# Start-up phase and first Strassen unit: product order, operand preparation, transpose banks, ada rows and engine assignment

A Trainium2 kernel in Tile, reviewed for correctness before it was run.

## The reference

~~~python
import jax, jax.numpy as jnp
from jax import lax
import numpy as np
D_MODEL = 1024
BATCH = 1
SEQ = 1024
DEPTH = 1
DEC_BATCH = 1
DEC_SEQ = 64
PAST_LEN = 1024
CHUNK = 64
EPS = 1e-6
N_BRANCH = 3
POOL_WINDOWS = (2, 4, 8, 16)
POOL_GROUPS = 4
POOL_GW = D_MODEL // 8
D_A = POOL_GROUPS * POOL_GW
POOL_HIST = 16 - 1
SGU_LEN = 128
SGU_GROUPS = 4
D_B = D_MODEL // 2
SGU_GW = D_B // SGU_GROUPS
GLA_HEADS = 4
GLA_DK = D_MODEL // 2 // GLA_HEADS
GLA_DV = D_MODEL // GLA_HEADS
D_CK = GLA_HEADS * GLA_DK
D_CV = GLA_HEADS * GLA_DV
GLA_RANK = 16
GLA_NORMALIZER = 16.0
GLA_BLOCK = CHUNK // 4
SPLIT_SIZES = (D_A, D_A, D_B, D_B, D_B, D_CK, D_CK, D_CV, D_CV, GLA_RANK, N_BRANCH * D_MODEL)
D_IN = 2 * D_A + 3 * D_B + 2 * D_CK + 2 * D_CV + GLA_RANK + N_BRANCH * D_MODEL
kernel_name = "hybrid_pool_sgu_gla_streaming_step"
def rmsnorm(x, g):
    xf = x.astype(jnp.float32)
    y = xf * lax.rsqrt(jnp.mean(xf * xf, axis=-1, keepdims=True) + EPS)
    return (y * g.astype(jnp.float32)).astype(x.dtype)
def layernorm(x, g):
    xf = x.astype(jnp.float32)
    mu = jnp.mean(xf, axis=-1, keepdims=True)
    xc = xf - mu
    y = xc * lax.rsqrt(jnp.mean(xc * xc, axis=-1, keepdims=True) + EPS)
    return (y * g.astype(jnp.float32)).astype(x.dtype)
def split_cols(z):
    idx = [int(i) for i in np.cumsum(SPLIT_SIZES)[:-1]]
    return jnp.split(z, idx, axis=-1)
def ada_modulation(c, w, b):
    mod = (jax.nn.silu(c) @ w + b)[:, None, :]
    shift, scale, gate = jnp.split(mod, 3, axis=-1)
    return shift, scale, gate
def pool_mixer(a, hist, pos0, pool_w, pool_scale):
    B, T, _ = a.shape
    full = jnp.concatenate([hist, a], axis=1)
    ff = full.astype(jnp.float32)
    cs = jnp.concatenate([jnp.zeros((B, 1, D_A), jnp.float32), jnp.cumsum(ff, axis=1)], axis=1)
    end = cs[:, POOL_HIST + 1:]
    pos = pos0 + jnp.arange(T)
    means = []
    for gi, w in enumerate(POOL_WINDOWS):
        sl = slice(gi * POOL_GW, (gi + 1) * POOL_GW)
        start = cs[:, POOL_HIST + 1 - w: POOL_HIST + 1 - w + T, sl]
        cnt = jnp.minimum(w, pos + 1).astype(jnp.float32)[None, :, None]
        means.append((end[..., sl] - start) / cnt)
    d = (jnp.concatenate(means, axis=-1) - ff[:, POOL_HIST:]).astype(a.dtype)
    d = d.reshape(B, T, POOL_GROUPS, POOL_GW)
    y = jnp.einsum('btgc,gcd->btgd', d, pool_w).reshape(B, T, D_A) * pool_scale
    new_hist = full[:, -POOL_HIST:]
    return y, new_hist
def sgu_mixer(u, v, norm_g, w_s, b_s):
    B, T, _ = v.shape
    L = min(T, SGU_LEN)
    nc = T // L
    vn = layernorm(v, norm_g)
    vr = vn.reshape(B, nc, L, SGU_GROUPS, SGU_GW)
    wm = jnp.tril(w_s[:, :L, :L])
    bias = b_s[:, :L].T[None, None, :, :, None]
    s = jnp.einsum('gij,bnjgc->bnigc', wm, vr) + bias
    return u * s.reshape(B, T, D_B), vn
def gla_scan(q, k, v, log_a, s0):
    B, T = q.shape[0], q.shape[1]
    pad = (-T) % GLA_BLOCK
    padt = lambda t: jnp.pad(t.astype(jnp.float32), ((0, 0), (0, pad), (0, 0), (0, 0)))
    def to_blocks(t):
        Tp, H, X = t.shape[1], t.shape[2], t.shape[3]
        return t.reshape(B, Tp // GLA_BLOCK, GLA_BLOCK, H, X).transpose(1, 0, 3, 2, 4)
    qb, kb, vb, gb = (to_blocks(padt(t)) for t in (q, k, v, log_a))
    mask = jnp.tril(jnp.ones((GLA_BLOCK, GLA_BLOCK), bool))[:, :, None]
    def step(S, inp):
        qi, ki, vi, gi = inp
        bc = jnp.cumsum(gi, axis=2)
        diff = bc[:, :, :, None, :] - bc[:, :, None, :, :]
        decay = jnp.where(mask, jnp.exp(jnp.where(mask, diff, 0.0)), 0.0)
        att = jnp.einsum('bhid,bhjd,bhijd->bhij', qi, ki, decay)
        o = jnp.einsum('bhij,bhjv->bhiv', att, vi) + jnp.einsum('bhid,bhdv->bhiv', qi * jnp.exp(bc), S)
        blast = bc[:, :, -1]
        kdec = ki * jnp.exp(blast[:, :, None, :] - bc)
        S = jnp.exp(blast)[..., None] * S + jnp.einsum('bhjd,bhjv->bhdv', kdec, vi)
        return S, o
    s_fin, ob = lax.scan(step, s0.astype(jnp.float32), (qb, kb, vb, gb))
    o = ob.transpose(1, 0, 3, 2, 4).reshape(B, T + pad, GLA_HEADS, GLA_DV)[:, :T]
    return o.astype(v.dtype), s_fin.astype(s0.dtype)
def mixer_layer(x, c, pool_hist, gla_state, pos0, lp):
    (ada_w, ada_b, pre_g, post_g, w_in, pool_w, pool_scale, sgu_g, sgu_w, sgu_b,
     wa2, ba, gla_g, w_oa, w_ob, w_oc, w_out) = lp
    B, T, _ = x.shape
    shift, scale, gate = ada_modulation(c, ada_w, ada_b)
    h = rmsnorm(x, pre_g) * (1.0 + scale) + shift
    z = h @ w_in
    a, g_a, u, v_b, g_b, q, k, v_c, g_c, z_lr, g_m = split_cols(z)
    y_a, new_hist = pool_mixer(a, pool_hist, pos0, pool_w, pool_scale)
    y_a = y_a * jax.nn.silu(g_a)
    y_b, v_rows = sgu_mixer(u, v_b, sgu_g, sgu_w, sgu_b)
    y_b = y_b * jax.nn.silu(g_b)
    log_a = jax.nn.log_sigmoid((z_lr @ wa2 + ba).astype(jnp.float32)) / GLA_NORMALIZER
    heads = lambda t, d: t.reshape(B, T, GLA_HEADS, d)
    o, new_state = gla_scan(heads(q, GLA_DK) * (GLA_DK ** -0.5), heads(k, GLA_DK),
                            heads(v_c, GLA_DV), heads(log_a, GLA_DK), gla_state)
    y_c = rmsnorm(o, gla_g).reshape(B, T, D_CV) * jax.nn.silu(g_c)
    gm = jax.nn.sigmoid(g_m)
    m = (gm[..., :D_MODEL] * (y_a @ w_oa)
         + gm[..., D_MODEL:2 * D_MODEL] * (y_b @ w_ob)
         + gm[..., 2 * D_MODEL:] * (y_c @ w_oc))
    out = m @ w_out
    x = x + gate * rmsnorm(out, post_g)
    return x, new_hist, new_state, v_rows
def setup_inputs(seed: int = 0) -> dict:
    key = jax.random.key(seed)
    ks = jax.random.split(key, 26)
    nrm = lambda k, shape, s: jax.random.normal(k, shape, jnp.float32) * s
    D = D_MODEL
    return {
        "x_prompt": nrm(ks[0], (BATCH, SEQ, D), 1.0),
        "x_sample": nrm(ks[1], (DEC_BATCH, DEC_SEQ, D), 1.0),
        "state_pool": nrm(ks[2], (DEPTH, DEC_BATCH, POOL_HIST, D_A), 1.0),
        "state_gla": nrm(ks[3], (DEPTH, DEC_BATCH, GLA_HEADS, GLA_DK, GLA_DV), 1.0),
        "c_prompt": nrm(ks[4], (BATCH, D), 1.0),
        "c_sample": nrm(ks[5], (DEC_BATCH, D), 1.0),
        "ada_w": nrm(ks[6], (DEPTH, D, 3 * D), 0.3 * D ** -0.5),
        "ada_b": nrm(ks[7], (DEPTH, 3 * D), 0.1),
        "pre_norm_g": 1.0 + nrm(ks[8], (DEPTH, D), 0.05),
        "post_norm_g": 1.0 + nrm(ks[9], (DEPTH, D), 0.05),
        "w_in": nrm(ks[10], (DEPTH, D, D_IN), D ** -0.5),
        "pool_w": nrm(ks[11], (DEPTH, POOL_GROUPS, POOL_GW, POOL_GW), POOL_GW ** -0.5),
        "pool_scale": 1.0 + nrm(ks[12], (DEPTH, D_A), 0.1),
        "sgu_norm_g": 1.0 + nrm(ks[13], (DEPTH, D_B), 0.05),
        "sgu_w": nrm(ks[14], (DEPTH, SGU_GROUPS, SGU_LEN, SGU_LEN), SGU_LEN ** -0.5),
        "sgu_b": 1.0 + nrm(ks[15], (DEPTH, SGU_GROUPS, SGU_LEN), 0.1),
        "gla_wa2": nrm(ks[16], (DEPTH, GLA_RANK, D_CK), GLA_RANK ** -0.5),
        "gla_ba": nrm(ks[17], (DEPTH, D_CK), 0.1),
        "gla_norm_g": 1.0 + nrm(ks[18], (DEPTH, GLA_DV), 0.05),
        "w_oa": nrm(ks[19], (DEPTH, D_A, D), D_A ** -0.5),
        "w_ob": nrm(ks[20], (DEPTH, D_B, D), D_B ** -0.5),
        "w_oc": nrm(ks[21], (DEPTH, D_CV, D), D_CV ** -0.5),
        "w_out": nrm(ks[22], (DEPTH, D, D), D ** -0.5),
    }
def reference(x_prompt, x_sample, state_pool, state_gla, c_prompt, c_sample,
              ada_w, ada_b, pre_norm_g, post_norm_g, w_in, pool_w, pool_scale,
              sgu_norm_g, sgu_w, sgu_b, gla_wa2, gla_ba, gla_norm_g,
              w_oa, w_ob, w_oc, w_out):
    params = (ada_w, ada_b, pre_norm_g, post_norm_g, w_in, pool_w, pool_scale,
              sgu_norm_g, sgu_w, sgu_b, gla_wa2, gla_ba, gla_norm_g,
              w_oa, w_ob, w_oc, w_out)
    xp, xs = x_prompt, x_sample
    bp = xp.shape[0]
    pool_p, gla_p, pool_s, gla_s, sgu_s = [], [], [], [], []
    for l in range(DEPTH):
        lp = tuple(p[l] for p in params)
        hist0 = jnp.zeros((bp, POOL_HIST, D_A), xp.dtype)
        s0 = jnp.zeros((bp, GLA_HEADS, GLA_DK, GLA_DV), state_gla.dtype)
        xp, hp, sp, _ = mixer_layer(xp, c_prompt, hist0, s0, 0, lp)
        xs, hs, ss, vs = mixer_layer(xs, c_sample, state_pool[l], state_gla[l], PAST_LEN, lp)
        pool_p.append(hp)
        gla_p.append(sp)
        pool_s.append(hs)
        gla_s.append(ss)
        sgu_s.append(vs)
    new_pool_prompt = jnp.stack(pool_p)
    new_gla_prompt = jnp.stack(gla_p)
    new_pool_sample = jnp.stack(pool_s)
    new_gla_sample = jnp.stack(gla_s)
    new_sgu_v_sample = jnp.stack(sgu_s)
    return (xp, xs, new_pool_prompt, new_gla_prompt, new_pool_sample, new_gla_sample, new_sgu_v_sample)
_drawn_inputs = setup_inputs
def setup_inputs(seed=0):
    import zlib
    import numpy as np
    out = dict(_drawn_inputs(seed))
    spreads = {}
    factors = {'state_pool': 5.544,
     'post_norm_g': 5.346,
     'pool_scale': 5.594,
     'sgu_b': 5.31,
     'gla_norm_g': 8.0}
    for name, (base, spread) in spreads.items():
        noise = np.random.default_rng([zlib.crc32(name.encode()), seed]).standard_normal(out[name].shape)
        drawn = base * np.exp(spread * noise) if base else spread * noise
        out[name] = __import__('jax').numpy.asarray(drawn.astype(out[name].dtype))
    for name, factor in factors.items():
        out[name] = (out[name] * factor).astype(out[name].dtype)
    return out
~~~

## The kernel before

This version passed the check below.

Parts that the change does not touch are left out, as marked.

~~~python
from collections import deque
from contextlib import ExitStack
from itertools import cycle
import concourse.bass as bass
import concourse.tile as tile
from concourse import mybir
from concourse._compat import with_exitstack
F32 = mybir.dt.float32
F32R = mybir.dt.float32r
BF16 = mybir.dt.bfloat16
U8 = mybir.dt.uint8
AF = mybir.ActivationFunctionType
ALU = mybir.AluOpType
AX = mybir.AxisListType
PSUM = bass.MemoryType.PSUM
P = 128
D = 1024
KB = D // P
TH = 512
NS = 64
SH = NS // 2
PC = TH + SH
CH = PC // 2
EPS = 1e-6
HIST = 15
LEVELS = (64, 32, 16, 8, 4, 2, 1)
WINDOWS = (2, 4, 8, 16)
O_A, O_GA, O_U, O_VB, O_GB = 0, 512, 1024, 1536, 2048
O_Q, O_K, O_VC, O_GC, O_ZLR, O_GM = 2560, 3072, 3584, 4608, 5632, 5648
UC = 256
BLK = PC + 16
AHEAD = 400
LATER = 1
NH = 56
NX = 12
NRAW, NW = 4, 4
R1 = R2 = R3 = 0.44
ROLES = {
# ... lines 39 to 42 left out
QUARTERS = (((0, 0),), ((0, 1),), ((1, 0), (1, 1)), (), ((1, 1),), (), ((0, 1),))
PLAIN = ("B11", "B21")
PRODUCTS = ("B11", "T2", "T1", "B21", "T3", "T4", "B22")
H_PLACES = (
# ... lines 47 to 51 left out
NCF = P + 64 + P
NCM = 7 * 64 + 2 * P
class InOrder:
    def __init__(self, tc, eng, cur):
        self._tc, self._eng, self._cur, self._last = tc, eng, cur, None
    def __getattr__(self, name):
# ... lines 58 to 101 left out
):
# ... lines 103 to 108 left out
    cpool = ctx.enter_context(tc.tile_pool(name="cpool", bufs=1))
    mpool = ctx.enter_context(tc.tile_pool(name="mpool", bufs=1))
    bpool = ctx.enter_context(tc.tile_pool(name="bpool", bufs=1))
    dpool = ctx.enter_context(tc.tile_pool(name="dpool", bufs=1, space=bass.MemoryType.DRAM))
    wstack = ExitStack()
    wpool = wstack.enter_context(tc.tile_pool(name="wpool", bufs=1, side="right"))
    hpool = ctx.enter_context(tc.tile_pool(name="hpool", bufs=1))
    psum = ctx.enter_context(tc.tile_pool(name="psum", bufs=1, space=PSUM))
    first = ExitStack()
    c1pool = first.enter_context(tc.tile_pool(name="c1pool", bufs=1))
    serial = [0]
# ... lines 120 to 122 left out
    def const(shape, dt, name):
        return cpool.tile(shape, dt, name=name, tag=name, bufs=1)
    def const1(shape, dt, name, bufs=1):
        return c1pool.tile(shape, dt, name=nm(name), tag=name, bufs=bufs)
    def dram(shape, name):
        return dpool.tile(shape, F32, name=name, tag=name, bufs=1)
    def stage(name, dt):
        return bpool.tile([P, BLK], dt, name=nm(name), tag="s", bufs=9)
    def blk(name, dt=F32):
        return cur["blk"](name, dt)
    def xslot(i, dt=F32):
        return bpool.tile([P, PC], dt, name=nm("x"), tag=f"x{i}", bufs=1)
    def slot(i, dt=F32):
        return (hpool if i < NH else cur["more"]).tile([P, PC], dt, name=nm("h"), tag=f"h{i}", bufs=1)
    def wslot(i, dt=F32):
        return cur["most"].tile([P, PC], dt, name=nm("w"), tag=f"w{i}", bufs=1)
    def taker(places, make=slot):
        it = iter(places)
        held = []
        def take(name, dt=F32R):
            held.append(next(it))
            return make(held[-1], dt)
        take.held = held
        return take
    def ring(places, make=xslot):
        return taker(cycle(places), make)
    cur["blk"] = ring(range(NX))
    latest = {}
    def behind():
        es = ExitStack()
        for i in latest.values():
            es.enter_context(tc.issue_after(i.ins))
        return es
    def ahead():
        return tc.high_priority(AHEAD) if cur["ahead"] else behind()
    roles = {}
    def role(name, dt=F32):
        return roles[name](name, dt)[:, 0:TH]
    def small(n):
        return mpool.tile([P, 8], F32, name=nm("sm"), tag="small", bufs=14)
    def scratch():
        return mpool.tile([P, 512], BF16, name=nm("scr"), tag="scr", bufs=1)
    third = psum.tile([P, 2, 512], F32, name="third", tag="third", bufs=1)
    def apsum():
        return psum.tile([P, 512], F32, name=nm("aps"), tag="aps", bufs=2)
    pair_ps = [psum.tile([P, 2, 512], F32, name=f"sps{i}", tag=f"sps{i}", bufs=1) for i in range(2)]
    pair_turn = [0]
    def spsum():
        pair_turn[0] += 1
        return pair_ps[1 - pair_turn[0] % 2]
    def halves(ap):
        return ap.rearrange("p (c n) -> p c n", c=2)
    cf = const([P, NCF], F32, "cf")
    one = cf[:, 0:P]
    recip = cf[:, P : P + 64].rearrange("p (g w) -> p g w", g=4)
    ident = cf[:, P + 64 :]
    crows = blk("crows")[:16, 0:P]
    rows = blk("rows")[:46, 0:P]
    cols = const([P, 62], F32, "cols")
    def rows_in(*pairs):
        for dst, src in pairs:
            sp.dma_start(dst, src.rearrange("o (r c) -> (o r) c", c=P))
    rows_in((crows[0:8, :], c_prompt), (crows[8:16, :], c_sample))
    sp.dma_start(cf, cst_f32)
    nhalf = const([P, 8], F32, "nhalf")
    dve.memset(nhalf, -0.5)
    pscale = const([P, 4], F32, "pscale")
    glag = const([P, 2], F32, "glag")
    th_c = const([P, 16], F32, "th_c")
    ccv = const([P, 16], F32, "ccv")
    cc = const([P, KB, 4], F32, "cc")
    ccs = const([P, KB, 4], F32R, "ccs")
    pair = const([4, 2], F32, "pair")
    pool.memset(cc, 0.0)
    mod_a = const([P, KB, 2], F32, "mod_a")
    mod_b = const([P, KB, 2], F32, "mod_b")
    ada_col = cols[:, 0:24]
    preg_col = cols[:, 24:32]
    ba_col = cols[:, 42:46]
    def condition():
        ps = apsum()
        c = cols[:, 46:62]
        pe.transpose(ps[:, 0:16], crows, ident[0:16, 0:16])
        dve.tensor_copy(c, ps[:, 0:16])
        act.activation(th_c, c, AF.Tanh, scale=0.5)
        dve.scalar_tensor_tensor(ccv, th_c, 1.0, c, op0=ALU.add, op1=ALU.mult)
        dve.tensor_scalar(
            cc[:, :, 0:2], ccv.rearrange("p (s k) -> p k s", s=2), 0.5, None, op0=ALU.mult
        )
        dve.tensor_copy(ccs[:, :, 0:2], cc[:, :, 0:2])
        dve.tensor_sub(ccs[:, :, 2:4], cc[:, :, 0:2], ccs[:, :, 0:2].bitcast(F32))
        dve.tensor_add(pair, ident[0:4, 0:2], ident[0:4, 2:4])
    def columns_in():
        rows_in(
            (rows[0:24, :], ada_b),
            (rows[24:32, :], pre_norm_g),
            (rows[32:36, :], pool_scale),
            (rows[36:38, :], gla_norm_g),
            (rows[38:42, :], sgu_norm_g),
            (rows[42:46, :], gla_ba),
        )
    def columns():
        ps = apsum()
        pe.transpose(ps[:, 0:46], rows, ident[0:46, 0:46])
        dve.tensor_copy(cols[:, 0:46], ps[:, 0:46])
        dve.tensor_scalar(pscale, cols[:, 32:36], 0.5, None, op0=ALU.mult)
        dve.tensor_scalar(glag, cols[:, 36:38], 0.5 * P ** -0.5, None, op0=ALU.mult)
    def rstd_of(dst, ss, n, scale, rowsn=P):
        dve.tensor_scalar(dst[:rowsn, :n], ss, scale, EPS, op0=ALU.mult, op1=ALU.add)
        return pool.tensor_tensor(dst[:rowsn, :n], dst[:rowsn, :n], nhalf[:rowsn, :n], op=ALU.pow)
    z_q = [dram([P, 2 * PC], f"z_q{i}") for i in range(4)]
    z_k = [dram([P, 2 * PC], f"z_k{i}") for i in range(4)]
    z_bc = [dram([P, 2 * TH], f"z_bc{i}") for i in range(4)]
# ... lines 236 to 247 left out
    def put_later(dst, src):
        later.append([LATER, dst, src])
    def dma(dst, src):
        if cur.get("in order"):
            with tc.issue_after(latest[sp].ins) if sp in latest else ExitStack():
                latest[sp] = sp.dma_start(dst, src)
        else:
            sp.dma_start(dst, src)
    def tick(steps=1):
        for e in later:
            e[0] -= steps
        while later and later[0][0] <= 0:
            _, dst, src = later.pop(0)
            dma(dst, src)
    def store(dst, pc, t):
# ... lines 263 to 267 left out
    xs = []
    hx = taker(range(18))
    def x_load(*rows):
        for i in rows:
            m = NS if i == 8 else P
            xt = [hx("x", F32), hx("x", F32)]
            for j in range(2):
                sp.dma_start(xt[j][:m, 0:512], x_src(i)[:, j * 512 : (j + 1) * 512])
            xs.append((xt, m))
    def x_norm(tiles):
        for xt, m in tiles:
            ss = small(2)
            for j in range(2):
                latest[act] = act.activation(
                    scratch()[:m, :], xt[j][:m, 0:512], AF.Square, accum_out=ss[:m, j : j + 1]
                )
            r = small(1)
            dve.tensor_add(r[:m, 0:1], ss[:m, 0:1], ss[:m, 1:2])
            latest[pool] = rstd_of(r, r[:m, 0:1], 1, 1.0 / D, m)
            for j in range(2):
                (pool if j and len(tiles) == 1 else dve).tensor_scalar(
                    xt[j][:m, 0:512], xt[j][:m, 0:512], r[:m, 0:1], None, op0=ALU.mult
                )
    def split(src, dst, hi_eng, lo_eng):
        hi, lo = dst
        if hi_eng is act:
            latest[hi_eng] = act.copy(hi, src)
        else:
            latest[hi_eng] = hi_eng.tensor_copy(hi, src)
        latest[lo_eng] = lo_eng.tensor_sub(lo, src, hi.bitcast(F32))
    places = {n: [] for n in PRODUCTS}
    Hb = {n: [None] * 4 for n in PRODUCTS}
    def late(name, dt=F32):
        return const1([P, 512], dt, "late", 4)
    xst = late("xst").rearrange("p (k n) -> p k n", k=KB)
    def x_sample_t():
        xt = xs[0][0]
        ps = apsum()
        for k in range(KB):
            pe.transpose(
                ps[:, k * NS : (k + 1) * NS],
                xt[k // 4][:NS, (k % 4) * P : (k % 4 + 1) * P],
                ident[:NS, :NS],
            )
        act.copy(xst, ps.rearrange("p (k n) -> p k n", k=KB))
    xT = {}
    def x_transpose(k, p):
        ps = apsum() if k % 4 == 3 else spsum()[:, 0, :]
        for i in range(4):
            pe.transpose(
                ps[:, i * P : (i + 1) * P],
                xs[1 + 4 * p + i][0][k // 4][:, (k % 4) * P : (k % 4 + 1) * P],
                ident,
            )
        t = xT[k, p] = slot((42 + 2 * k + p) % NH)[:, 0:TH]
        if k % 2:
            latest[dve] = dve.tensor_copy(t, ps)
        else:
            latest[act] = act.copy(t, ps)
    def x_blocks(j):
        t = []
        for k in (2 * j, 2 * j + 1):
            tt = []
            for p in range(2):
                q = blk("t")[:, 0:PC]
                if k % 2 and p:
                    act.activation(
                        q[:, 0:TH], xT[k, p], AF.Identity,
                        scale=mod_a[:, k, 0:1], bias=mod_b[:, k, 0:1],
                    )
                else:
                    dve.tensor_scalar(
                        q[:, 0:TH], xT[k, p], mod_a[:, k, 0:1], mod_b[:, k, 0:1],
                        op0=ALU.mult, op1=ALU.add,
                    )
                act.activation(
                    q[:, TH:PC], xst[:, k, p * SH : (p + 1) * SH], AF.Identity,
                    scale=mod_a[:, k, 1:2], bias=mod_b[:, k, 1:2],
                )
                tt.append(q)
            t.append(tt)
        strassen_b(Hb, j, t[0], t[1], taker(H_PLACES[j]))
    def strassen_b(dst, j, b1, b2, alloc):
        b11, b12 = b1
        b21, b22 = b2
        def put(name, src, he, le):
            hl = (alloc(name), alloc(name))
            split(src, hl, he, le)
            dst[name][j] = hl
            places[name] += alloc.held[-2:]
        if dst is not Hb:
            t2 = stage("T", F32)[:, 0:PC]
            put("B11", b11, act, dve)
            dve.tensor_sub(b11, b12, b11)
            dve.tensor_sub(t2, b22, b11)
            put("T2", t2, act, dve)
            put("T1", b11, act, dve)
            put("B21", b21, act, dve)
            pool.tensor_sub(b12, b22, b12)
            put("T3", b12, act, dve)
            pool.tensor_sub(b21, b21, t2)
            put("T4", b21, act, dve)
            put("B22", b22, act, dve)
            return
        t1, t2, t3, t4 = (stage("T", F32)[:, 0:PC] for _ in range(4))
        put("B11", b11, act, dve)
        dve.tensor_sub(t1, b12, b11)
        dve.tensor_sub(t2, b22, t1)
        put("T2", t2, act, dve)
        put("T1", t1, act, dve if j == 3 else pool)
        with behind() if j == 3 else ExitStack():
            put("B21", b21, act, dve)
            pool.tensor_sub(t3, b22, b12)
            put("T3", t3, act, dve)
            pool.tensor_sub(t4, b21, t2)
            put("T4", t4, act, dve)
            put("B22", b22, act, pool)
    def ada_load(q):
        out = []
        for k in range(KB):
            w = (slot(10 + 8 * q + k) if q else stage("adaw", F32))[:, 0:512]
            out.append(w)
            sp.dma_start(
                w.rearrange("p (s c) -> p s c", s=2),
                adaw[k * P : (k + 1) * P, 0 : 2 * D].rearrange("p (s c) -> p s c", s=2)[
                    :, :, q * UC : (q + 1) * UC
                ],
            )
        return out
    accs = {}
    def ada_row(q, ks=range(KB)):
        if q not in accs:
            accs[q] = apsum()
        for k in ks:
            w = aw[q][k]
            if q:
                pe.matmul(accs[q][0:4, :], cc[:, k, :], w, start=(k == 0), stop=(k == KB - 1))
                continue
            hi, lo = whl("ahi", "whi"), whl("alo", "wlo")
            act.copy(hi, w)
            dve.tensor_sub(lo, w, hi.bitcast(F32))
            pe.matmul(accs[q][0:4, :], ccs[:, k, :], hi, start=(k == 0), stop=False)
            pe.matmul(accs[q][0:4, :], ccs[:, k, :], lo, start=False, stop=(k == KB - 1))
    def ada_shift_scale(q):
        m = late("modrow")[0:4, :]
        act.copy(m, accs[q][0:4, :])
        pst = accs[q]
        for b in range(4):
            o, mb = pst[:, 2 * b : 2 * b + 2], m[:, b * P : (b + 1) * P]
            if q:
                latest[pe] = pe.transpose(o, mb[0:2, :], ident[0:2, 0:2])
            else:
                latest[pe] = pe.matmul(o, mb, pair, start=True, stop=True)
        v = pst[:, 0:8].rearrange("p (b s) -> p b s", s=2)
        ks = slice(2 * q, 2 * q + 2)
        for s in range(2):
            ma = mod_a[:, ks, s]
            dve.tensor_add(mod_b[:, ks, s], v[:, 0:2, s], ada_col[:, ks])
            dve.scalar_tensor_tensor(
                ma, v[:, 2:4, s], 1.0, ada_col[:, 8 + 2 * q : 10 + 2 * q], op0=ALU.add, op1=ALU.add
            )
            dve.tensor_mul(ma, ma, preg_col[:, ks])
    def ada_gate():
        for j in range(2):
            accs = [const1([P, 512], F32, "late", 4) for _ in range(2)]
            for k in range(KB):
                w = const1([P, 512], F32, "late", 4)
                sp.dma_start(
                    w[:, 0:512],
                    adaw[k * P : (k + 1) * P, 2 * D + j * 512 : 2 * D + (j + 1) * 512],
                )
                for s in range(2):
                    if k == 0:
                        dve.tensor_scalar(
                            accs[s][:, 0:512], w[:, 0:512], cc[:, k, s : s + 1], None, op0=ALU.mult
                        )
                    else:
                        dve.scalar_tensor_tensor(
                            accs[s][:, 0:512],
                            w[:, 0:512],
                            cc[:, k, s : s + 1],
                            accs[s][:, 0:512],
                            op0=ALU.mult,
                            op1=ALU.add,
                        )
                yield 1.3
            bb = const1([P, 512], F32, "late", 4)
            sp.dma_start(
                bb[:, 0:512],
                ada_b[0:1, 2 * D + j * 512 : 2 * D + (j + 1) * 512].broadcast_to([P, 512]),
            )
            pg = const1([P, 512], F32, "late", 4)
            sp.dma_start(
                pg[:, 0:512], post_norm_g[0:1, j * 512 : (j + 1) * 512].broadcast_to([P, 512])
            )
            for s in range(2):
                ps = apsum()
                pe.matmul(ps, one, accs[s][:, 0:512], start=True, stop=True)
                g = accs[s]
                dve.tensor_add(g[:, 0:512], ps, bb[:, 0:512])
                dve.scalar_tensor_tensor(
                    g[:, 0:512], g[:, 0:512], 0.5, pg[:, 0:512], op0=ALU.mult, op1=ALU.mult
                )
                sp.dma_start(z_gate[s][j], g[:, 0:512])
                yield 2.0
    def whl(name, tag):
        return wpool.tile(
            [P, 512], F32R, name=nm(name), tag=tag, bufs=NW
        )
    turn = [0]
    def w_split(src, nkk):
        hi = whl("hi", "whi")[:, 0 : nkk * P].rearrange("p (k c) -> p k c", c=P)
        lo = whl("lo", "wlo")[:, 0 : nkk * P].rearrange("p (k c) -> p k c", c=P)
        turn[0] += 1
        with ahead():
            act.copy(hi, src)
            dve.tensor_sub(lo, src, hi.bitcast(F32))
        return hi, lo
    def w_raw(src, c0, nkk):
        v = src.rearrange("(k two p) n -> two p k n", two=2, p=P)
        raw = []
        for j in range(2):
            r = wpool.tile([P, 4, UC], F32, name=nm("raw"), tag="wraw", bufs=NRAW)
            sp.dma_start(r[:, :nkk, :], v[j][:, :, c0 : c0 + UC])
            raw.append(r)
        return raw
    def s_unit(src, c0, Bb, nkk, post, off=0, raw=None, feed=None):
        if raw is None:
            with ahead():
                raw = w_raw(src, c0, nkk)
        def A(i, j):
            return raw[j][:, :nkk, i * P : (i + 1) * P]
        def sf(a, b, sub, e):
            t = wpool.tile([P, 4, P], F32, name=nm("sf"), tag="wsf", bufs=3)
            t = t[:, :nkk, :]
            with ahead():
                (e.tensor_sub if sub else e.tensor_add)(t, a, b)
            return t
        late_e = dve if src is woc else pool
        s1 = sf(A(1, 0), A(1, 1), False, dve)
        s2 = sf(s1, A(0, 0), True, dve)
        def step(ps, w, name, kk, first):
            hi, lo = w
            bh, bl = Bb[name][kk]
            kw = {"skip_group_check": not first}
            for c in range(2):
                o = ps[:, c, 0:CH]
                cs = slice(c * CH, (c + 1) * CH)
                pe.matmul(o, hi[:, kk, :], bh[:, cs], start=(first and kk == 0), stop=False, **kw)
                pe.matmul(o, hi[:, kk, :], bl[:, cs], start=False, stop=False, **kw)
            for c in range(2):
                cs = slice(c * CH, (c + 1) * CH)
                pe.matmul(
                    ps[:, c, 0:CH], lo[:, kk, :], bh[:, cs], start=False, stop=(kk == nkk - 1), **kw
                )
        def product(ps, w, name, first):
            w = w_split(w, nkk)
            for kk in range(nkk):
                step(ps, w, name, kk, first)
        def view(t):
            return halves(t[:, off : off + PC])
        (pA, pB), pC = pair_ps, third
        vA, vB, vC = (x[:, :, 0:CH] for x in (pA, pB, pC))
        u, c22 = stage("u", F32), stage("c22", F32)
        blk_now = cur["blk"]
        if feed:
            assert not unfinished
            ws = [w_split(w, nkk) for w in (A(0, 0), s2, s1)]
            for kk in range(nkk):
                feed(kk)
                for ps, w, name in zip((pA, pB, pC), ws, ("B11", "T2", "T1")):
                    step(ps, w, name, kk, True)
            feed(nkk)
            p1 = stage("p1", F32)
            act.copy(view(p1), vA)
            yield nkk
            dve.tensor_add(view(u), view(p1), vB)
            act.copy(vB, view(u))
            act.copy(view(c22), vC)
            yield nkk
            yield nkk
        else:
            product(pA, A(0, 0), "B11", True)
            yield nkk
            yield from finish_unit()
            act.copy(vB, vA)
            product(pB, s2, "T2", False)
            act.copy(view(u), vB)
            yield nkk
            product(pC, s1, "T1", True)
            act.copy(view(c22), vC)
            yield nkk
        def out(i, ps):
            direct = getattr(post, "direct", None)
            if direct:
                direct(i, 0, ps)
            else:
                t = stage("c", F32)
                act.copy(view(t), ps)
                post(i, 0, t)
        product(pA, A(0, 1), "B21", False)
        out(0, vA)
        yield nkk
        s3 = sf(A(0, 0), A(1, 0), True, late_e)
        product(pB, s3, "T3", False)
        dve.tensor_add(view(c22), view(c22), vB)
        yield nkk
        s4 = sf(A(0, 1), s2, True, late_e)
        def rest():
            product(pB, A(1, 1), "T4", False)
            out(1, vB)
            yield nkk
            product(pC, s4, "B22", False)
            dve.tensor_add(view(u), view(u), vC)
            post(0, 1, u)
            post(1, 1, c22)
            yield nkk
        unfinished.append((rest(), blk_now))
    unfinished = []
    def finish_unit():
        while unfinished:
            g, own = unfinished.pop()
            for _ in range(2):
                now, cur["blk"] = cur["blk"], own
                c = next(g)
                cur["blk"] = now
                yield c
    lc = {}
    hist_s = const1([P, 4, HIST], F32, "hist_s")
    cm = const([P, NCM], U8, "cm")
    eye_m = cm[:, 448 : 448 + P]
    up_m = cm[:, 448 + P : 448 + 2 * P]
    def late_consts():
# ... lines 601 to 603 left out
        for i in range(2):
            mt = blk("mask")[:, 0 : NCM // 2]
            ms_ = slice(i * NCM // 2, (i + 1) * NCM // 2)
            sp.dma_start(mt, cst_mask[:, ms_])
            pool.tensor_copy(cm[:, ms_], mt)
        sp.dma_start(plw, pool_w[0].rearrange("g c d -> c g d"))
        sp.dma_start(
            sgub, sgu_b[0].rearrange("g i -> (g i)").unsqueeze(0).broadcast_to([P, 512])
        )
        dve.memset(wmT, 0.0)
        ps = apsum()
        wt = blk("sguw")
        sp.dma_start(
            wt[:, 0:512].rearrange("p (g j) -> p g j", g=4), sgu_w[0].rearrange("g i j -> i g j")
        )
        for g in range(4):
            pe.transpose(ps[:, g * P : (g + 1) * P], wt[:, g * P : (g + 1) * P], ident)
        dve.copy_predicated(
            wmT,
# ... lines 623 to 625 left out
        ht = blk("hist")
        sp.dma_start(ht[:HIST, 0:512], state_pool[0, 0])
        ps = apsum()
        for g in range(4):
            pe.transpose(
                ps[:, g * HIST : (g + 1) * HIST],
                ht[:HIST, g * P : (g + 1) * P],
                ident[:HIST, :HIST],
            )
        dve.tensor_copy(hist_s, ps[:, 0 : 4 * HIST].rearrange("p (g t) -> p g t", g=4))
    def decay_in():
        wa2 = late("wa2", F32R)[0:96, :]
        w3 = blk("w3")
        for i in range(6):
            sp.dma_start(w3[16 * i : 16 * i + 16, 0:512], gla_wa2[0])
        wz = blk("wz")[:, 0:P].rearrange("p (k n) -> p k n", k=KB)
        sp.dma_start(wz, win[:, O_ZLR : O_ZLR + 16].rearrange("(k p) n -> p k n", p=P))
        yield
        act.copy(wa2, w3[0:96, 0:512])
        dve.tensor_sub(wa2[64:96, :], w3[64:96, 0:512], wa2[64:96, :].bitcast(F32))
        wzs = const1([P, KB, 32], F32R, "once")
        act.copy(wzs[:, :, 0:16], wz)
        dve.tensor_sub(wzs[:, :, 16:32], wz, wzs[:, :, 0:16].bitcast(F32))
        yield wa2, wzs
    def decay(din):
# ... lines 651 to 743 left out
        yield 2.0
    def win_unit(c0, post, off=0):
        return s_unit(win, c0, Hb, 4, post, off)
    def keep(dst):
        def post(i, p, t):
            store(dst[i], p, t[:, 0:PC])
        return post
    def post_v(head):
        def post(i, p, t):
            ps = apsum()
            for c in range(4):
# ... lines 755 to 776 left out
    def silu_post(done):
        def post(i, p, t):
            t = t[:, 0:PC]
            silu2(t)
# ... lines 781 to 785 left out
    def post_gm(b0):
        def post(i, p, t):
            act.activation(t[:, 0:PC], t[:, 0:PC], AF.Tanh, scale=0.5)
            store(z_gm[b0 + i], p, t[:, 0:PC])
# ... lines 790 to 811 left out
    def post_a(unit):
        def mean_minus(d, s, e, n, w):
# ... lines 814 to 816 left out
            )
        def post(i, p, t):
            g = 2 * unit + i
            w = WINDOWS[g]
# ... lines 821 to 867 left out
    def post_vb(unit):
        def post(i, p, t):
            g = 2 * unit + i
            gs = slice(g * P, (g + 1) * P)
# ... lines 872 to 952 left out
    def post_u(unit):
        def post(i, p, t):
            st["u", 2 * unit + i, p] = t
        return post
    def post_gb(unit):
# ... lines 958 to 962 left out
        return silu_post(done)
    def load(src, c0, n, name, alloc=None):
        t = (alloc or blk)(name, F32)
        sp.dma_start(t[:, 0:n], src[:, c0 : c0 + n])
# ... lines 967 to 984 left out
    def decayed(q, k, bc, W, L):
        nch = W // L
        bv = bc[:, :W].rearrange("p (c t) -> p c t", t=L)
        E = small(nch)
# ... lines 989 to 1000 left out
    def snew():
        st["S"] = 1 - st.get("S", 1)
        return mpool.tile([P, 256], F32, name=nm("S"), tag=f"S{st['S']}", bufs=1)
    def rload(name, src, c0):
        return load(src, c0, TH, name, lambda name, dt: role(name))
    def gla(head, h):
# ... lines 1007 to 1020 left out
        for li, s in enumerate(LEVELS[:-1]):
            X = role("X")
# ... lines 1023 to 1121 left out
    def gla_sample():
        W = 4 * NS
# ... lines 1124 to 1163 left out
        for li, s in enumerate(LEVELS):
            if s == 64:
                continue
            X = role("X")
# ... lines 1168 to 1223 left out
        yield 4.0
    def pair_in(z, p, alloc, raw_alloc):
        t = load(z, p * PC, PC, "raw", raw_alloc)[:, 0:PC]
        hl = (alloc("hi", F32R), alloc("lo", F32R))
# ... lines 1228 to 1238 left out
    def w_unit(src, c0, nk, alloc=None):
        out = []
        for k0 in range(0, nk, 4):
            r = wpool.tile([P, 4, UC], F32, name=nm("raw"), tag="wraw", bufs=NRAW)
# ... lines 1243 to 1258 left out
    def post_m(br, u):
# ... lines 1260 to 1269 left out
        if br == 2 and u == 3:
            for p in range(2):
                for i in range(2):
                    early[i, p] = fetch(i, p)
        def post(i, p, t):
            th, m = early.get((i, p)) or fetch(i, p)
            src = t[:, 0:PC]
# ... lines 1277 to 1401 left out
    def wo_in(n):
        out = []
        def op(eng, f, dst, a, b):
            getattr(eng, f)(kept[dst][0], kept[a][0], kept[b][0])
        def drop(name):
# ... lines 1407 to 1436 left out
    def out_phase(w, sums):
# ... lines 1438 to 1449 left out
        ob = {}
        def final(i, h, t, eng, n=P):
            act.activation(scratch()[:n, :], t[:n, :], AF.Square, accum_out=ss[i][:n, h : h + 1])
            ob[i, h] = t if eng is pool else take()[0][:, 0:512]
# ... lines 1454 to 1498 left out
        for n, name in enumerate(("B11", "B21", "T2", "T3", "T4", "T1", "B22")):
# ... lines 1500 to 1516 left out
            for i in range(4):
# ... lines 1518 to 1534 left out
                if n in (0, 2, 3):
                    part[n, i] = take()[0][:, 0:512]
                    act.copy(part[n, i], ps)
                elif n == 1:
                    t = part[0, i]
                    dve.tensor_add(t, t, ps)
                    final(i, 0, t, pool)
                elif n == 4:
                    finish()
                    final(i, 1, ps, dve)
                elif n == 5:
                    t = part[3, i]
                    dve.tensor_add(t, t, ps)
# ... lines 1548 to 1558 left out
            if n == 3:
                tps[1] = apsum()
                tail(tps[1], [kept["A10", kk] for kk in range(4)], 0, True, False)
                for kk in range(4):
                    give(*kept["A10", kk][2:])
            if n == 4:
                tail(tps[1], w, 1, False, True)
            for kk in range(4):
                give(*Mb[name, kk][2:], *w[kk][2:])
            w = nxt
            if n == 3:
                gate_in(1)
                tail_out(0, tps[0])
            elif n == 4:
                finish()
                tail_out(1, tps[1])
            elif n == 5:
                finish()
        finish()
    def run(*gens):
        for g in gens:
            for _ in g:
# ... lines 1581 to 1584 left out
    def weave(main, side, ratio):
        credit = 0.0
        for c in main:
            tick()
            credit += c * ratio
            while credit > 0:
                try:
                    credit -= next(side)
                    tick()
                except StopIteration:
                    credit = -1e9
        run(side)
    def entered(g):
        for _ in range(3):
            next(g)
            tick()
        return g
    with first:
        cur["ahead"] = False
        condition()
        x_load(8, 0, 1, 2, 3, 4, 5, 6, 7)
        aw = [ada_load(0)]
        columns_in()
        aw += [ada_load(1)]
        raw = w_raw(win, O_Q, 4)
        aw += [ada_load(2)]
        din = decay_in()
        next(din)
        aw += [ada_load(3)]
        cur["blk"] = ring([*range(4, 12), 0, 1])
        x_norm(xs[0:1])
        x_sample_t()
        x_norm(xs[1:5])
        for k in range(KB):
            x_transpose(k, 0)
            if k % 2:
                x_norm(xs[5 + k // 2 : 6 + k // 2])
        for k in range(KB):
            ada_row(0, [k])
            x_transpose(k, 1)
        columns()
        for j in range(3):
            n = 2 if j else 0
            ada_row(j + 1, range(n))
            ada_shift_scale(j)
            ada_row(j + 1, range(n, KB))
            if j < 2:
                x_blocks(j)
        def feed(j):
            if j == 0:
                x_blocks(2)
                ada_shift_scale(3)
            if j == 2:
                x_blocks(3)
                cur["blk"] = ring([10, 11, *range(10)])
            if j == 4:
                cur["chain"] = ()
                cur["ahead"] = True
        run(s_unit(win, O_Q, Hb, 4, keep(z_q[0:2]), raw=raw, feed=feed))
        low = decay(din)
        next(low)
        run(finish_unit())
        next(low)
        weave(
            chain(win_unit(O_K, keep(z_k[0:2])), win_unit(O_Q + 256, keep(z_q[2:4]))),
            low,
            1.0,
        )
        late_consts()
        run(win_unit(O_K + 256, keep(z_k[2:4])))
        vs = [win_unit(O_VC + head * 256, post_v(head)) for head in range(4)]
        gcs = [win_unit(O_GC + head * 256, post_gc(head)) for head in range(4)]
        gm = [win_unit(O_GM + j * 256, post_gm(2 * j)) for j in range(12)]
        for name, where in ROLES.items():
            roles[name] = ring(where)
        cur["blk"] = stage
        run(vs[0], gcs[0])
        weave(
            chain(*(g for i in range(1, 4) for g in (vs[i], gcs[i]))),
# ... lines 1664 to 1667 left out
        for u in range(2):
            run(
                win_unit(O_A + u * 256, post_a(u), off=HIST),
                win_unit(O_GA + u * 256, post_ga(u)),
            )
        cur["blk"] = ring([11])
        roles["X"] = ring([8, 9])
        weave(
            entered(
                chain(
                    *(
                        win_unit(o + u * 256, post(u))
                        for u in range(2)
                        for o, post in ((O_U, post_u), (O_GB, post_gb))
                    )
                )
# ... lines 1684 to 1686 left out
        )
        run(win_unit(O_VB, post_vb(0)), win_unit(O_VB + 256, post_vb(1)))
        weave(sgu(), entered(chain(*gm[0:3])), 3.0)
        roles["X"] = ring(ROLES["X"])
        gate_steps = ada_gate()
        def last_units():
            for g in gm[3:]:
                for i, c in enumerate(g):
                    yield c
                    if i % 2 == 0:
                        next(gate_steps, None)
        def last_heads():
            yield from gla(2, 1)
# ... lines 1700 to 1703 left out
        weave(last_units(), last_heads(), R3)
        run(gate_steps)
        tick(LATER)
    def in_order():
        out = [i for n in PRODUCTS for i in places[n]]
        for n in PRODUCTS:
            places[n].clear()
# ... lines 1711 to 1719 left out
    a_free = in_order()
    def units(w, blocks, nkk, br, us=range(4)):
        for u in us:
            yield from s_unit(
                w, u * UC, blocks, nkk, post_m(br, u), feed=None if u or not br else fed
            )
    cur["more"] = ctx.enter_context(tc.tile_pool(name="more", bufs=1))
# ... lines 1727 to 1768 left out
    cur["most"] = ctx.enter_context(tc.tile_pool(name="most", bufs=1, side="right"))
# ... lines 1770 to 1772 left out
_INS = [
# ... lines 1774 to 1777 left out
_OUTS = [
# ... lines 1779 to 1798 left out
def kernel(**inputs):
# ... lines 1800 to 1811 left out
    for name, a in given:
        arrays[f"in_{name}_dram"] = a
        args.append(
            nc.dram_tensor(
# ... lines 1816 to 1818 left out
    for i, shape in enumerate(_OUTS):
        args.append(
            nc.dram_tensor(f"out_{i}_dram", shape, F32, kind="ExternalOutput").ap()
# ... lines 1822 to 1827 left out
~~~

## The change

The change shortens the start of the kernel. The first weight unit now begins with the three products whose right-hand operands need no sums (B11, B21, B22), and the T operands are formed afterwards in `x_sums`. The transposes of x rotate over six PSUM banks, and the first ada quarter uses plain fp32 matmuls like the other three. Several small DMAs move to the ACT queue, and some elementwise work moves from GpSimd to VectorE.

~~~diff
--- before.py
+++ after.py
@@ -178,22 +178,20 @@
     ident = cf[:, P + 64 :]
     crows = blk("crows")[:16, 0:P]
     rows = blk("rows")[:46, 0:P]
     cols = const([P, 62], F32, "cols")
-    def rows_in(*pairs):
+    def rows_in(eng, *pairs):
         for dst, src in pairs:
-            sp.dma_start(dst, src.rearrange("o (r c) -> (o r) c", c=P))
-    rows_in((crows[0:8, :], c_prompt), (crows[8:16, :], c_sample))
+            eng.dma_start(dst, src.rearrange("o (r c) -> (o r) c", c=P))
+    rows_in(sp, (crows[0:8, :], c_prompt), (crows[8:16, :], c_sample))
     sp.dma_start(cf, cst_f32)
     nhalf = const([P, 8], F32, "nhalf")
     dve.memset(nhalf, -0.5)
     pscale = const([P, 4], F32, "pscale")
     glag = const([P, 2], F32, "glag")
     th_c = const([P, 16], F32, "th_c")
     ccv = const([P, 16], F32, "ccv")
     cc = const([P, KB, 4], F32, "cc")
-    ccs = const([P, KB, 4], F32R, "ccs")
-    pair = const([4, 2], F32, "pair")
     pool.memset(cc, 0.0)
     mod_a = const([P, KB, 2], F32, "mod_a")
     mod_b = const([P, KB, 2], F32, "mod_b")
     ada_col = cols[:, 0:24]
@@ -208,13 +206,11 @@
         dve.scalar_tensor_tensor(ccv, th_c, 1.0, c, op0=ALU.add, op1=ALU.mult)
         dve.tensor_scalar(
             cc[:, :, 0:2], ccv.rearrange("p (s k) -> p k s", s=2), 0.5, None, op0=ALU.mult
         )
-        dve.tensor_copy(ccs[:, :, 0:2], cc[:, :, 0:2])
-        dve.tensor_sub(ccs[:, :, 2:4], cc[:, :, 0:2], ccs[:, :, 0:2].bitcast(F32))
-        dve.tensor_add(pair, ident[0:4, 0:2], ident[0:4, 2:4])
     def columns_in():
         rows_in(
+            act,
             (rows[0:24, :], ada_b),
             (rows[24:32, :], pre_norm_g),
             (rows[32:36, :], pool_scale),
             (rows[36:38, :], gla_norm_g),
@@ -284,9 +280,9 @@
             r = small(1)
             dve.tensor_add(r[:m, 0:1], ss[:m, 0:1], ss[:m, 1:2])
             latest[pool] = rstd_of(r, r[:m, 0:1], 1, 1.0 / D, m)
             for j in range(2):
-                (pool if j and len(tiles) == 1 else dve).tensor_scalar(
+                dve.tensor_scalar(
                     xt[j][:m, 0:512], xt[j][:m, 0:512], r[:m, 0:1], None, op0=ALU.mult
                 )
     def split(src, dst, hi_eng, lo_eng):
         hi, lo = dst
@@ -310,10 +306,11 @@
                 ident[:NS, :NS],
             )
         act.copy(xst, ps.rearrange("p (k n) -> p k n", k=KB))
     xT = {}
+    banks = cycle([t[:, i, :] for i in range(2) for t in (*pair_ps, third)])
     def x_transpose(k, p):
-        ps = apsum() if k % 4 == 3 else spsum()[:, 0, :]
+        ps = next(banks)
         for i in range(4):
             pe.transpose(
                 ps[:, i * P : (i + 1) * P],
                 xs[1 + 4 * p + i][0][k // 4][:, (k % 4) * P : (k % 4 + 1) * P],
@@ -323,12 +320,17 @@
         if k % 2:
             latest[dve] = dve.tensor_copy(t, ps)
         else:
             latest[act] = act.copy(t, ps)
+    bt = {}
+    def hput(name, j, src, alloc):
+        hl = (alloc(name), alloc(name))
+        split(src, hl, act, dve)
+        Hb[name][j] = hl
+        places[name] += alloc.held[-2:]
     def x_blocks(j):
         t = []
         for k in (2 * j, 2 * j + 1):
-            tt = []
             for p in range(2):
                 q = blk("t")[:, 0:PC]
                 if k % 2 and p:
                     act.activation(
@@ -343,46 +345,52 @@
                 act.activation(
                     q[:, TH:PC], xst[:, k, p * SH : (p + 1) * SH], AF.Identity,
                     scale=mod_a[:, k, 1:2], bias=mod_b[:, k, 1:2],
                 )
-                tt.append(q)
-            t.append(tt)
-        strassen_b(Hb, j, t[0], t[1], taker(H_PLACES[j]))
+                t.append(q)
+        alloc = taker(H_PLACES[j])
+        bt[j] = t, alloc
+        for name, q in (("B11", t[0]), ("B21", t[2]), ("B22", t[3])):
+            hput(name, j, q, alloc)
+    def x_sums(*js):
+        t2 = {}
+        for j in js:
+            (b11, b12, b21, b22), alloc = bt[j]
+            dve.tensor_sub(b11, b12, b11)
+            t2[j] = stage("T", F32)[:, 0:PC]
+            dve.tensor_sub(t2[j], b22, b11)
+            hput("T2", j, t2[j], alloc)
+        for j in js:
+            (b11, b12, b21, b22), alloc = bt[j]
+            hput("T1", j, b11, alloc)
+        for j in js:
+            (b11, b12, b21, b22), alloc = bt[j]
+            dve.tensor_sub(b12, b22, b12)
+            hput("T3", j, b12, alloc)
+        for j in js:
+            (b11, b12, b21, b22), alloc = bt.pop(j)
+            dve.tensor_sub(b21, b21, t2[j])
+            hput("T4", j, b21, alloc)
     def strassen_b(dst, j, b1, b2, alloc):
         b11, b12 = b1
         b21, b22 = b2
         def put(name, src, he, le):
             hl = (alloc(name), alloc(name))
             split(src, hl, he, le)
             dst[name][j] = hl
             places[name] += alloc.held[-2:]
-        if dst is not Hb:
-            t2 = stage("T", F32)[:, 0:PC]
-            put("B11", b11, act, dve)
-            dve.tensor_sub(b11, b12, b11)
-            dve.tensor_sub(t2, b22, b11)
-            put("T2", t2, act, dve)
-            put("T1", b11, act, dve)
-            put("B21", b21, act, dve)
-            pool.tensor_sub(b12, b22, b12)
-            put("T3", b12, act, dve)
-            pool.tensor_sub(b21, b21, t2)
-            put("T4", b21, act, dve)
-            put("B22", b22, act, dve)
-            return
-        t1, t2, t3, t4 = (stage("T", F32)[:, 0:PC] for _ in range(4))
+        t2 = stage("T", F32)[:, 0:PC]
         put("B11", b11, act, dve)
-        dve.tensor_sub(t1, b12, b11)
-        dve.tensor_sub(t2, b22, t1)
+        dve.tensor_sub(b11, b12, b11)
+        dve.tensor_sub(t2, b22, b11)
         put("T2", t2, act, dve)
-        put("T1", t1, act, dve if j == 3 else pool)
-        with behind() if j == 3 else ExitStack():
-            put("B21", b21, act, dve)
-            pool.tensor_sub(t3, b22, b12)
-            put("T3", t3, act, dve)
-            pool.tensor_sub(t4, b21, t2)
-            put("T4", t4, act, dve)
-            put("B22", b22, act, pool)
+        put("T1", b11, act, dve)
+        put("B21", b21, act, dve)
+        pool.tensor_sub(b12, b22, b12)
+        put("T3", b12, act, dve)
+        pool.tensor_sub(b21, b21, t2)
+        put("T4", b21, act, dve)
+        put("B22", b22, act, dve)
     def ada_load(q):
         out = []
         for k in range(KB):
             w = (slot(10 + 8 * q + k) if q else stage("adaw", F32))[:, 0:512]
@@ -398,27 +406,18 @@
     def ada_row(q, ks=range(KB)):
         if q not in accs:
             accs[q] = apsum()
         for k in ks:
-            w = aw[q][k]
-            if q:
-                pe.matmul(accs[q][0:4, :], cc[:, k, :], w, start=(k == 0), stop=(k == KB - 1))
-                continue
-            hi, lo = whl("ahi", "whi"), whl("alo", "wlo")
-            act.copy(hi, w)
-            dve.tensor_sub(lo, w, hi.bitcast(F32))
-            pe.matmul(accs[q][0:4, :], ccs[:, k, :], hi, start=(k == 0), stop=False)
-            pe.matmul(accs[q][0:4, :], ccs[:, k, :], lo, start=False, stop=(k == KB - 1))
+            pe.matmul(
+                accs[q][0:4, :], cc[:, k, :], aw[q][k], start=(k == 0), stop=(k == KB - 1)
+            )
     def ada_shift_scale(q):
         m = late("modrow")[0:4, :]
         act.copy(m, accs[q][0:4, :])
         pst = accs[q]
         for b in range(4):
             o, mb = pst[:, 2 * b : 2 * b + 2], m[:, b * P : (b + 1) * P]
-            if q:
-                latest[pe] = pe.transpose(o, mb[0:2, :], ident[0:2, 0:2])
-            else:
-                latest[pe] = pe.matmul(o, mb, pair, start=True, stop=True)
+            latest[pe] = pe.transpose(o, mb[0:2, :], ident[0:2, 0:2])
         v = pst[:, 0:8].rearrange("p (b s) -> p b s", s=2)
         ks = slice(2 * q, 2 * q + 2)
         for s in range(2):
             ma = mod_a[:, ks, s]
@@ -490,9 +489,9 @@
             r = wpool.tile([P, 4, UC], F32, name=nm("raw"), tag="wraw", bufs=NRAW)
             sp.dma_start(r[:, :nkk, :], v[j][:, :, c0 : c0 + UC])
             raw.append(r)
         return raw
-    def s_unit(src, c0, Bb, nkk, post, off=0, raw=None, feed=None):
+    def s_unit(src, c0, Bb, nkk, post, off=0, raw=None, feed=None, begin=None):
         if raw is None:
             with ahead():
                 raw = w_raw(src, c0, nkk)
         def A(i, j):
@@ -502,9 +501,9 @@
             t = t[:, :nkk, :]
             with ahead():
                 (e.tensor_sub if sub else e.tensor_add)(t, a, b)
             return t
-        late_e = dve if src is woc else pool
+        late_e = dve if begin or src is woc else pool
         s1 = sf(A(1, 0), A(1, 1), False, dve)
         s2 = sf(s1, A(0, 0), True, dve)
         def step(ps, w, name, kk, first):
             hi, lo = w
@@ -529,9 +528,28 @@
         (pA, pB), pC = pair_ps, third
         vA, vB, vC = (x[:, :, 0:CH] for x in (pA, pB, pC))
         u, c22 = stage("u", F32), stage("c22", F32)
         blk_now = cur["blk"]
-        if feed:
+        if begin:
+            ws = [w_split(w, nkk) for w in (A(0, 0), A(0, 1), sf(A(0, 1), s2, True, dve))]
+            for kk in range(nkk):
+                begin(kk)
+                for ps, w, name in zip((pB, pA, pC), ws, ("B11", "B21", "B22")):
+                    step(ps, w, name, kk, True)
+            begin(nkk)
+            c11 = stage("c11", F32)
+            act.copy(view(c11), vB)
+            yield nkk
+            product(pB, s2, "T2", False)
+            dve.tensor_add(view(c11), view(c11), vA)
+            post(0, 0, c11)
+            act.copy(view(u), vB)
+            yield nkk
+            product(pA, s1, "T1", True)
+            act.copy(view(c22), vA)
+            dve.tensor_add(view(u), view(u), view(c22))
+            yield nkk
+        elif feed:
             assert not unfinished
             ws = [w_split(w, nkk) for w in (A(0, 0), s2, s1)]
             for kk in range(nkk):
                 feed(kk)
@@ -564,21 +582,23 @@
             else:
                 t = stage("c", F32)
                 act.copy(view(t), ps)
                 post(i, 0, t)
-        product(pA, A(0, 1), "B21", False)
-        out(0, vA)
-        yield nkk
+        if not begin:
+            product(pA, A(0, 1), "B21", False)
+            out(0, vA)
+            yield nkk
         s3 = sf(A(0, 0), A(1, 0), True, late_e)
         product(pB, s3, "T3", False)
         dve.tensor_add(view(c22), view(c22), vB)
         yield nkk
-        s4 = sf(A(0, 1), s2, True, late_e)
+        s4 = None if begin else sf(A(0, 1), s2, True, late_e)
         def rest():
             product(pB, A(1, 1), "T4", False)
             out(1, vB)
             yield nkk
-            product(pC, s4, "B22", False)
+            if not begin:
+                product(pC, s4, "B22", False)
             dve.tensor_add(view(u), view(u), vC)
             post(0, 1, u)
             post(1, 1, c22)
             yield nkk
@@ -1600,48 +1620,52 @@
             tick()
         return g
     with first:
         cur["ahead"] = False
+        columns_in()
         condition()
         x_load(8, 0, 1, 2, 3, 4, 5, 6, 7)
         aw = [ada_load(0)]
-        columns_in()
-        aw += [ada_load(1)]
         raw = w_raw(win, O_Q, 4)
-        aw += [ada_load(2)]
+        aw += [ada_load(q) for q in range(1, 4)]
         din = decay_in()
         next(din)
-        aw += [ada_load(3)]
         cur["blk"] = ring([*range(4, 12), 0, 1])
         x_norm(xs[0:1])
         x_sample_t()
         x_norm(xs[1:5])
         for k in range(KB):
             x_transpose(k, 0)
             if k % 2:
                 x_norm(xs[5 + k // 2 : 6 + k // 2])
+        columns()
         for k in range(KB):
+            x_transpose(k, 1)
             ada_row(0, [k])
-            x_transpose(k, 1)
-        columns()
-        for j in range(3):
-            n = 2 if j else 0
-            ada_row(j + 1, range(n))
-            ada_shift_scale(j)
-            ada_row(j + 1, range(n, KB))
-            if j < 2:
-                x_blocks(j)
-        def feed(j):
-            if j == 0:
+        def rows_of(q):
+            ada_row(q, range(2))
+            ada_shift_scale(q - 1)
+            ada_row(q, range(2, KB))
+        rows_of(1)
+        x_blocks(0)
+        rows_of(2)
+        def begin(j):
+            if j == 1:
+                x_sums(0)
+                x_blocks(1)
+                rows_of(3)
+            elif j == 2:
+                ada_shift_scale(3)
                 x_blocks(2)
-                ada_shift_scale(3)
-            if j == 2:
+                x_sums(1)
+            elif j == 3:
                 x_blocks(3)
+            elif j == 4:
+                x_sums(2, 3)
                 cur["blk"] = ring([10, 11, *range(10)])
-            if j == 4:
                 cur["chain"] = ()
                 cur["ahead"] = True
-        run(s_unit(win, O_Q, Hb, 4, keep(z_q[0:2]), raw=raw, feed=feed))
+        run(s_unit(win, O_Q, Hb, 4, keep(z_q[0:2]), raw=raw, begin=begin))
         low = decay(din)
         next(low)
         run(finish_unit())
         next(low)
~~~

## The check

The check is the build for the chip, then a run in the instruction-level simulator with its race detector on. The run must end, and the outputs must be finite and agree with the reference within bounds. The ways it can end:

A. it passes
B. a data race: two accesses to the same memory (SBUF, PSUM or DRAM) that nothing orders, a PSUM bank conflict among them
C. a semaphore race: a wait that different increments can meet, or an increment or clear that is not ordered with a wait and can change what the wait sees
D. deadlock or hang: instructions wait on each other for ever, whether the build finds the cycle, the simulator stops, or the run times out
E. NaN or inf turns up in an output or on the way
F. wrong values: finite, but they differ from the reference by more than the check allows
G. a read of memory that was never written or still holds another tile's data, or an access out of bounds
H. the build refuses the kernel: no space, an operand or instruction that the hardware rules do not allow, or a check of the builder such as low-precision accumulation
I. the chip stops the program with an error

## The review, before the run

**Algebra of the `begin` path.** Write P1=A00·B11, P2=A01·B21, P3=s4·B22, P5=s1·T1, P6=s2·T2, P7=s3·T3.
- The loop leaves P1 in `pB`, P2 in `pA` and P3 in `pC`.
- `c11` is P1 copied out, then P1+P2, which is C11.
- T2 accumulates on `pB`, giving U2=P1+P6, and `u` copies it.
- T1 restarts `pA`, so `c22`=P5 and `u`=U2+P5.
- T3 gives `pB`=U2+P7 and `c22`=P5+U2+P7, which is C22.
- T4 on `pB` gives C21. `u`+`vC`=U2+P5+P3 is C12, and the skipped B22 product is already in `pC`.

All four blocks match the old unit. `s4 = A(0,1) - s2` is unchanged.

**PSUM accumulation.** Each of the six banks carries one open group during the interleaved loop, started at `kk == 0` and stopped at `kk == 3`. T2, T3 and T4 use `first=False` on columns whose bits P1 set. T1 uses `first=True` on `pA`, after `dve.tensor_add(view(c11), view(c11), vA)` was traced. At the end of the unit `pB` and `pC` are live and `pA` is free, as before, so `next(low)` meets the same state. `spsum` loses 12 calls, an even number, so its alternation is unchanged.

**Transpose banks.** `banks` yields six distinct banks of tiles that live for the whole kernel. With two `aps` banks this makes eight. All transposes are traced before the first product, and Tile orders bank reuse.

**`aps`, two slots.** `columns` now precedes `accs[0]`. `accs[2]` is first written after `ada_shift_scale(0)`, and `accs[3]` after `ada_shift_scale(1)`. At most two are live.

**x slots, one buffer each.** `x_blocks(0)` takes 4–7, (1) takes 8–11, (2) takes 0, 1, 4, 5, and (3) takes 6–9. `x_sums(0)` runs in `begin(1)`, before 4 and 5 return in `begin(2)`. `x_sums(1)` runs in `begin(2)`, before 8 and 9 return in `begin(3)`. Slots 0 and 1 (`crows`, `rows`) are finished by `condition` and `columns`.

**h slots.** This place deserves the least trust: `H_PLACES` is hidden and was laid out for the old product order. Its 56 slots overlap x rows (0–17), ada weights (18–41) and `xT` (42–55, 0, 1).
- The same first six places per j are taken at the same stage as before: j=0 after ada row 1, j=1 after row 2, j=2 after row 3.
- The other eight places are taken later than before, so no place is claimed while an earlier tile still has untraced readers that the old order had already traced.
- `places[name] += alloc.held[-2:]` records the real places, so `in_order` stays consistent.

**Other rotating tags.**
- `wsf` (3): s1, s2 and s4 fill it, and s3 comes after the last reads of all three.
- `whi`/`wlo` (4): three weights plus T2, then T1 reuses a finished slot.
- `s` (9): eight `adaw` tiles end with `ada_row(0)`, then come four T tiles, c11, u and c22.
- `late` (4): xst plus passing modrows.

**Operand readiness.** `x_blocks(j)` needs `mod_a` columns 2j and 2j+1, and each `ada_shift_scale(j)` is traced earlier. Each `step` at kk finds B11, B21 and B22 for kk already set. T2 runs after `x_sums(2, 3)`.

**In-place sums.** b11 becomes b12−b11, t2 is b22−b11, b12 becomes b22−b12, and b21 becomes b21−t2. The plain operands are split before being overwritten, and Tile tracks the write-after-read.

**Ada quarter 0.** `cc` is zeroed, then columns 0:2 are filled. The fp32 matmul and two-row transpose are the form quarters 1–3 already used, so `ccs` and `pair` are no longer needed in the visible code.

**DMA on ACT.** These are plain fp32 copies into a fresh slot. ACT may issue them, as the Trainium skill's "DMA: Bandwidth & Descriptors" states. `InOrder` is only partly visible, but DMA results already feed `issue_after` elsewhere.

**Numerics.** Only fp32 addition order changes, and plain fp32 replaces a hi/lo split.

Chances: A 88%, B 1%, C 1%, D 4%, E 1%, F 2%, G 1%, H 2%, I 0%.

Forecast: A

## The result

The version passed the check. It also gave the right result on a Trainium2 chip.

## An earlier try

An earlier version of this change read memory that it had not written, or went out of bounds:

~~~text
RuntimeError: Attempt to read data for sbuf tensor u_132_605 (id: 142) accessed memory that's partially uninitialized
~~~

From that version to this one:

~~~diff
--- before.py
+++ after.py
@@ -540,19 +540,19 @@
             act.copy(view(c11), vB)
             yield nkk
             product(pB, s2, "T2", False)
             dve.tensor_add(view(c11), view(c11), vA)
             post(0, 0, c11)
             act.copy(view(u), vB)
             yield nkk
             product(pA, s1, "T1", True)
             act.copy(view(c22), vA)
-            dve.tensor_add(u, u, c22)
+            dve.tensor_add(view(u), view(u), view(c22))
             yield nkk
         elif feed:
             assert not unfinished
             ws = [w_split(w, nkk) for w in (A(0, 0), s2, s1)]
             for kk in range(nkk):
                 feed(kk)
                 for ps, w, name in zip((pA, pB, pC), ws, ("B11", "T2", "T1")):
                     step(ps, w, name, kk, True)
             feed(nkk)
~~~

## Which parts matter

Each of these was run through the same check:

- the change without its part at lines 182 to 217 (from `def rows_in(*pairs):`) of the kernel before: passed the check

## Why

The passing run shows that the change as a whole holds. The earlier try isolates one risky line. The rest is argued from the code.

**Written extent of the `s` tiles.** `TH = 512` and `SH = 32` give `PC = 544`, and `BLK = PC + 16` makes every `stage` tile 560 columns wide. For this unit `off` is 0, so `view(t)` covers columns 0 to 543. In the `begin` branch `u` is written by `act.copy(view(u), vB)` and `c22` by `act.copy(view(c22), vA)`, so columns 544 to 559 of both stay unwritten. The earlier try had `dve.tensor_add(u, u, c22)`, which reads all 560, and the simulator stopped on `u_132_605` as "partially uninitialized". The final line, `dve.tensor_add(view(u), view(u), view(c22))`, reads only what was written. The consumer `keep` also stops at `t[:, 0:PC]`.

**PSUM sums.** The loop puts B11 in `pB`, B21 in `pA` and B22 in `pC`. T2, T3 and T4 then run on `pB` with `first=False`, so they add onto sums whose bits B11 set. `act.copy(view(c11), vB)` only reads PSUM, so no ScalarE write enters the accumulation. T1 restarts `pA` with `first=True`. That is safe because `dve.tensor_add(view(c11), view(c11), vA)` comes earlier in the code and Tile orders the read before the overwrite. Passing `True` for T2 would have dropped the B11 product from three output blocks (not run).

**B22 is multiplied once.** `pC` already holds it when `rest` runs, and `if not begin:` skips the second product. Without that guard `w_split` would be handed `None`, since `s4 = None if begin`. Had `s4` still been formed there, the same product would be added again with `first=False`, doubling it in the `post(0, 1, u)` block (neither was run).

**Single-buffer x slots.** After `ring([*range(4, 12), 0, 1])` the four `x_blocks` calls take 4–7, 8–11, then 0, 1, 4, 5, then 6–9. `x_sums(0)` in `begin(1)` reads slots 4–7 before `x_blocks(2)` writes 4 and 5. `x_sums(1)` in `begin(2)` reads 8–11 before `x_blocks(3)` writes 8 and 9. Had `x_sums(1)` been placed after `x_blocks(3)`, the write of slot 8 would stand earlier in the code than the reads that free it. Were VectorE and ScalarE held to code order, that would be a deadlock over slots (not run).

**Two `aps` slots.** `columns()` stands before the first write of `accs[0]` in the code. `rows_of(2)` needs the slot that `ada_shift_scale(0)` finished, and `rows_of(3)` the one that `ada_shift_scale(1)` finished. At most two are live.

**Operand readiness.** `ada_shift_scale(3)` stands before `x_blocks(3)`. `x_sums(2, 3)` is called in `begin(4)`, before `product(pB, s2, "T2", False)`. Each `step` at `kk` finds the plain blocks for that `kk` already split.

**Part left out.** The change without lines 182 to 217 also passed. There the row loads stay on SP, and `ccs` and `pair` are still built. The pass therefore does not depend on the ACT-queue loads or on dropping those tiles.

**Not settled.** The contents of `H_PLACES` and most of `InOrder` are left out, so the h-slot argument rests on the order of claims and on the pass. No run isolates the six-bank transpose ring, the plain fp32 ada quarter, or the moves from GpSimd to VectorE.

## On a chip

For this version the chip run closes the question of results, since it gave the right one; nothing shown gives its time. In general the chip has no guard on PSUM accumulation flags: the Trainium skill's "PSUM — Partial Sum Buffer" says a wrong flag yields wrong numbers without an error, so the chip's right result matters for the T2, T3 and T4 products that add onto earlier sums.

## The review in hindsight

The forecast was right. The steps that decided it were the block algebra, traced product by product through `pA`, `pB` and `pC`, and the slot counts for the x ring and the two `aps` buffers.

One real gap remains. Under "Other rotating tags" the review counted tiles, "then come four T tiles, c11, u and c22", but never compared the width of those tiles with the width written. `stage` allocates `[P, BLK]`, 560 columns, while `view` covers 544. The line `dve.tensor_add(view(u), view(u), view(c22))` is safe because all three operands go through `view`, and the earlier try failed exactly there. Chance G was set at 1% without that check. Reading `BLK = PC + 16` beside `halves(t[:, off : off + PC])` would have closed it before any run.

## What to carry to other kernels

When a new code path does arithmetic on tiles allocated wider than the data, compare the columns each instruction reads with the columns already written; here one line with bare tile names in place of views stopped the simulator. When products are reordered over shared PSUM banks, list for each bank which product starts the group, which ones add to it, and who reads before the restart. The Trainium skill's "PSUM — Partial Sum Buffer" warns that a wrong start flag can give wrong numbers with no error.
